# A change to a kernel

A Trainium2 kernel in Tile for eight cores. Each change is traced through the code before it is run; then its result is given, and at the end why.

## The inputs

From the reference program:

~~~python
D_MODEL = 1024
BATCH = 1
SEQ = 512
DEPTH = 1
HEAD_DIM = 64
RWKV_HEADS = 8
RWKV_WIDTH = RWKV_HEADS * HEAD_DIM
ATT_Q_HEADS = 8
ATT_KV_HEADS = 2
ATT_GROUP = ATT_Q_HEADS // ATT_KV_HEADS
ATT_WIDTH = ATT_Q_HEADS * HEAD_DIM
KV_WIDTH = ATT_KV_HEADS * HEAD_DIM
WINDOW = 128
BLOCK = 128
DECAY_LORA = 32
ICLR_LORA = 32
GATE_LORA = 96
D_FF = 2816
N_BRANCH = 2
RMS_EPS = 1e-6
GN_EPS = 64e-5
RWKV_COLS = 3 * RWKV_WIDTH + DECAY_LORA + ICLR_LORA + GATE_LORA
ATT_COLS = ATT_WIDTH + 2 * KV_WIDTH
GATE_COLS = N_BRANCH * D_MODEL
IN_COLS = RWKV_COLS + ATT_COLS + GATE_COLS
kernel_name = "rwkv7_swa_sink_macaron_hybrid"
_first_inputs = setup_float32
_narrow_inputs = setup_float32
~~~

The reference program's inputs, by name, type and shape, before any split over the cores:

~~~text
x: bfloat16 [1, 512, 1024]
ffn1_norm: bfloat16 [1, 1024]
ffn1_w_gate: bfloat16 [1, 1024, 2816]
ffn1_w_up: bfloat16 [1, 1024, 2816]
ffn1_w_down: bfloat16 [1, 2816, 1024]
mix_norm: bfloat16 [1, 1024]
w_in: bfloat16 [1, 1024, 4512]
rwkv_mu: bfloat16 [1, 1696]
rwkv_w0: bfloat16 [1, 512]
rwkv_w_lora_up: bfloat16 [1, 32, 512]
rwkv_a0: bfloat16 [1, 512]
rwkv_a_lora_up: bfloat16 [1, 32, 512]
rwkv_g_lora_up: bfloat16 [1, 96, 512]
rwkv_k_k: bfloat16 [1, 512]
rwkv_k_a: bfloat16 [1, 512]
rwkv_r_k: bfloat16 [1, 8, 64]
rwkv_ln_w: bfloat16 [1, 512]
rwkv_ln_b: bfloat16 [1, 512]
attn_q_norm: bfloat16 [1, 64]
attn_k_norm: bfloat16 [1, 64]
attn_sinks: bfloat16 [1, 8]
w_branch_rwkv: bfloat16 [1, 512, 1024]
w_branch_attn: bfloat16 [1, 512, 1024]
w_out: bfloat16 [1, 1024, 1024]
ffn2_norm: bfloat16 [1, 1024]
ffn2_w_gate: bfloat16 [1, 1024, 2816]
ffn2_w_up: bfloat16 [1, 1024, 2816]
ffn2_w_down: bfloat16 [1, 2816, 1024]
final_norm: bfloat16 [1, 1024]
~~~

## The kernel

This version passes the check below. Parts that the changes do not touch are left out, as marked.

~~~python
import contextlib
from concourse import mybir, bass
RG = [list(range(8))]
BF = mybir.dt.bfloat16
F32 = mybir.dt.float32
U16 = mybir.dt.uint16
ACT = mybir.ActivationFunctionType
OP = mybir.AluOpType
AX = mybir.AxisListType
EXP_SET = "exp_and_others"
D, T, FF, NW = 1024, 512, 352, 800
MT = [(0, 128), (128, 128), (256, 96)]
def input_shard_spec():
    s = ("core_a", "core_b", "hbm")
    spec = {}
    for f in ("ffn1", "ffn2"):
        spec[f + "_w_gate"] = (None, None, s)
        spec[f + "_w_up"] = (None, None, s)
        spec[f + "_w_down"] = (None, s, None)
    for n in ("rwkv_w0", "rwkv_a0", "rwkv_k_k", "rwkv_k_a", "rwkv_ln_w", "rwkv_ln_b", "attn_sinks"):
        spec[n] = (None, s)
    spec["rwkv_r_k"] = (None, s, None)
# ... lines 23 to 25 left out
def kernel(tc, ins, outs):
# ... lines 27 to 29 left out
    V, G = nc.vector, nc.gpsimd
    with tc.sbuf_pool(name="sb", bufs=1) as sb, tc.sbuf_pool(name="tmp", bufs=2) as tp, tc.psum_pool(
        name="psb", bufs=6
    ) as ppb, tc.psum_pool(name="psa", bufs=2) as ppa:
        def bank(name, dt=F32, tag="b"):
            pool = ppb if tag == "b" else ppa
            return pool.tile([128, 512] if dt == F32 else [128, 1024], dt, name=name, tag=tag)
        def late(inst, after):
            tc.add_manual_dep(
                inst.ins, after.ins.name,
                mybir.DependencyInfo(mybir.DependencyClass.Sync, mybir.DependencyReason.DATA), reason="late",
            )
        def const_mask(name, shape, dt, steps):
            t = sb.tile(shape, dt, name=name)
            G.memset(t[:], 1.0)
            for pat, cop, base, cm in steps:
                G.affine_select(
                    out=t[:], in_=t[:], pattern=pat, compare_op=cop, fill=0.0, base=base, channel_multiplier=cm
                )
            return t
        ident = const_mask("ident", [128, 128], BF, [([[-1, 128]], OP.is_equal, 0, 1)])
        ones = sb.tile([128, 128], BF, name="ones")
        V.memset(ones[:], 1.0)
        onew = sb.tile([128, 512], BF, name="onew", tag="f2a")
        V.memset(onew[:], 1.0)
        onef = sb.tile([128, 128], F32, name="onef")
        V.memset(onef[:], 1.0)
        dcol = sb.tile([128, 1], BF, name="dcol")
        V.memset(dcol[:], 1.0 / D)
        avg = sb.tile([128, 1], F32, name="avg")
        V.memset(avg[:], 1.0 / 128)
        mhalf = sb.tile([128, 8], F32, name="mhalf")
        V.memset(mhalf[:], -0.5)
        identf = sb.tile([128, 128], F32, name="identf")
# ... lines 64 to 66 left out
        xt = [sb.tile([128, D], BF, name=f"x{i}", tag=f"x{i}") for i in range(4)]
# ... lines 68 to 70 left out
        def load_ffn(f, after=None):
            ds = []
            for nm in ("gate", "up"):
                t = sb.tile([128, 8, FF], BF, name=f"{f}{nm}", tag=f"w{nm}")
# ... lines 75 to 78 left out
            t = sb.tile([128, 3, D], BF, name=f"{f}down", tag="wdown")
            ds.append(nc.sync.dma_start(t[:, 0:2, :], ins[f"{f}_w_down"][0, 0:256, :].rearrange("(k p) d -> p k d", p=128)))
            ds.append(nc.sync.dma_start(t[0:96, 2, :], ins[f"{f}_w_down"][0, 256:352, :]))
            w[f + "down"] = t
            if after is not None:
                for d in ds:
                    late(d, after)
        rows = sb.tile([32, 128], BF, name="rows")
# ... lines 87 to 95 left out
        xo = sb.tile([64, D], BF, name="xo")
        nc.sync.dma_start(xo[:], ins["x"][0, bass.ds(pid * 64, 64), :])
        win = sb.tile([128, 8, NW], BF, name="win")
        wsrc = ins["w_in"][0].rearrange("(k p) c -> p k c", p=128)
        nc.sync.dma_start(win[:, :, 192:352], wsrc[:, :, 1536:1696])
        for j in range(3):
            nc.sync.dma_start(win[:, :, j * 64 : j * 64 + 64], wsrc[:, :, bass.ds(pid * 64 + j * 512, 64)])
        brow = sb.tile([1, 768], BF, name="brow")
        for j in range(3):
# ... lines 105 to 113 left out
        wza = sb.tile([65, 128], BF, name="wza")
# ... lines 115 to 119 left out
        wgl = sb.tile([96, 64], BF, name="wgl")
        nc.sync.dma_start(wgl[:], ins["rwkv_g_lora_up"][0])
        nc.sync.dma_start(win[:, :, 352:416], wsrc[:, :, bass.ds(pid * 64 + 1696, 64)])
        kvh = nc.sync.snap(pid // 4)
        nc.sync.dma_start(win[:, :, 416:480], wsrc[:, :, bass.ds(kvh * 64 + 2208, 64)])
        nc.sync.dma_start(win[:, :, 480:544], wsrc[:, :, bass.ds(kvh * 64 + 2336, 64)])
        for j in range(2):
            nc.sync.dma_start(
                win[:, :, 544 + j * 128 : 672 + j * 128], wsrc[:, :, bass.ds(pid * 128 + 2464 + j * 1024, 128)]
            )
        frow = sb.tile([1, D], BF, name="frow")
# ... lines 131 to 137 left out
        amask = sb.tile([128, 2, 256], BF, name="amask")
# ... lines 139 to 143 left out
        sel = sb.tile([128, 4, 64], BF, name="sel")
        G.memset(sel[:], 0.0)
        vb, qvb = (sb.tile([128, 4, 128], BF, name=n) for n in ("vb", "qvb"))
        gl = sb.tile([128, 4, 128], F32, name="gl")
        yg = sb.tile([128, 4, 128], BF, name="yg")
# ... lines 149 to 151 left out
        for n in ("LakT", "AT0", "A0", "MrbT", "MrkT"):
            pw_out[n] = sb.tile([128, 4, 128], BF, name=n)
            G.memset(pw_out[n][:], 0.0)
        def bc(ap, n=4):
            return ap.unsqueeze(1).to_broadcast([ap.shape[0], n, ap.shape[1]])
        E_ = mybir.EngineType
        order = tc.manual_schedule(engines={E_.PE, E_.Activation, E_.DVE, E_.Pool})
        order.__enter__()
        selb = sb.tile([128, 16], F32, name="selb")
# ... lines 161 to 163 left out
        pairm = sb.tile([128, 2, 64], F32, name="pairm")
        for h in range(2):
            V.tensor_tensor(pairm[:, h, :], identf[:, 0:64], identf[:, 64:128], OP.add)
        def warm(src, n):
            wu = bank("wu", tag="a")
            for _ in range(n):
                n_ = src.shape[-1]
                mm(wu[:, 0:n_], lhsT=ident[:], rhs=src, start=True, stop=True, skip_group_check=True)
# ... lines 172 to 174 left out
        cols = sb.tile([128, 32], F32, name="cols")
# ... lines 176 to 179 left out
        ss1 = sb.tile([128, 4], F32, name="ss1")
        xps = [bank(f"xps{k}", BF) for k in range(4)]
        for i in range(4):
            junk = tp.tile([128, D], BF, name="junk", tag="j2")
# ... lines 184 to 190 left out
        rs1 = sb.tile([128, 4], F32, name="rs1")
        V.tensor_scalar(ss1[:], ss1[:], 1.0 / D, 1e-6, OP.mult, OP.add)
        G.tensor_tensor(rs1[:], ss1[:], mhalf[:, 0:4], OP.pow)
        xn = [sb.tile([128, 4, T], BF, name=f"xn{h}", tag=f"xe{h}") for h in range(2)]
        for k in range(8):
            src = xps[k // 2][:, (k % 2) * 512 : (k % 2) * 512 + 512]
            if k % 2 == 1:
                act(xn[k // 4][:, k % 4, :], src, ACT.Copy, scale=cols[:, k : k + 1])
            else:
                V.tensor_scalar(xn[k // 4][:, k % 4, :], src, cols[:, k : k + 1], None, OP.mult)
        rb1 = sb.tile([128, T], F32, name="rb1")
        def make_rb1():
            dg1 = sb.tile([128, 4, 128], F32, name="dg1", tag="f2a")
            prb = bank("prb", tag="a")
            for i in range(4):
                V.tensor_scalar(dg1[:, i, :], identf[:], rs1[:, i : i + 1], None, OP.mult)
                mm(prb[:, i * 128 : i * 128 + 128], lhsT=onef[:], rhs=dg1[:, i, :], start=(i == 0), stop=(i == 3))
            act(rb1[:], prb[:], ACT.Copy)
        hs_last = [None]
        def ffn(f, rhs, rb, recv, cc, first=None, khalf=False, after_silu=None):
            ps_, hs, sgs = {}, [], []
            for mi in range(3):
                ps_["gate", mi] = bank(f"pgate{mi}")
            for ks in (range(4), range(4, 8)) if khalf else ():
                for mi, (m0, mn) in enumerate(MT):
                    for k in ks:
                        mm(
                            ps_["gate", mi][0:mn, :], lhsT=w[f + "gate"][:, k, m0 : m0 + mn], rhs=rhs(k),
                            start=(k == 0), stop=(k == 7),
                        )
            for nm in ("gate", "up"):
                for mi, (m0, mn) in enumerate(MT):
# ... lines 223 to 225 left out
                    if nm == "up" or not khalf:
                        for k in range(8):
                            mm(p[0:mn, :], lhsT=w[f + nm][:, k, m0 : m0 + mn], rhs=rhs(k), start=(k == 0), stop=(k == 7))
                    if first is not None:
                        first()
                        first = None
                    if nm == "gate":
                        tg = sb.tile([128, T], F32, name="tg", tag=f"ft{mi}")
# ... lines 234 to 236 left out
                        sgs.append(tg)
                        if mi == 2 and after_silu is not None:
                            after_silu()
                    else:
                        h = sb.tile([128, T], BF, name=f"ffh{mi}")
                        V.tensor_tensor(
                            h[0:mn, :].rearrange("p (i s q) -> p s i q", i=4, s=8),
                            sgs[mi][0:mn, :].rearrange("p (s i q) -> p s i q", i=4, s=8),
                            p[0:mn, :].rearrange("p (s i q) -> p s i q", i=4, s=8), OP.mult,
                        )
                        hs.append(h)
                        hs_last[0] = hs[0]
            for q in range(4):
                part = sb.tile([128, 4, 256], BF, name=f"part{q}")
                pds_ = [bank("pd") for a in range(2)]
                def down(a, mis):
                    for ii in range(2):
                        i = 2 * a + ii
                        for mi in mis:
                            m0, mn = MT[mi]
                            mm(
                                pds_[a][:, ii * 256 : ii * 256 + 256], lhsT=hs[mi][0:mn, i * 128 : i * 128 + 128],
                                rhs=w[f + "down"][0:mn, mi, q * 256 : q * 256 + 256],
                                start=(mi == 0 and ii == 0), stop=True, skip_group_check=True,
                            )
                def evac(a):
                    dst = part[:, 2 * a : 2 * a + 2, :].rearrange("p i d -> p (i d)")
                    if a == 0:
                        V.tensor_copy(dst, pds_[a][:])
                    else:
                        act(dst, pds_[a][:], ACT.Copy)
                if q == 0:
                    for mis in ((0, 1), (2,)):
                        for a in range(2):
                            down(a, mis)
                    evac(0)
                    evac(1)
                else:
                    for a in range(2):
                        down(a, range(3))
                        evac(a)
                inc = cc.remote_dma_broadcast_einops(
                    recv[q][:].rearrange("p i d -> p (i d)"), part[:].rearrange("p i d -> p (i d)"),
                    remote_sem=cc.sems[q], rearrange="R (S q) F -> S (R q) F",
                )
                cc.wait_inc(cc.sems[q], inc, acquire=[recv[q][:]])
        def new_recv(n):
            return [sb.tile([128, 4, 256], BF, name=f"recv{n}{q}", tag=f"recv{q}") for q in range(4)]
        def new_every(n):
            return (
                [sb.tile([128, T, 4], BF, name=f"ev{n}{h}", tag=f"ev{h}" if n == 1 else f"xe{h}") for h in range(2)],
                sb.tile([128, 8, 64], F32, name=f"rbn{n}"),
            )
        recv = new_recv(1)
        ev1, rbm = new_every(1)
        c1s = contextlib.ExitStack()
        c1 = c1s.enter_context(
            tc.collective(replica_groups=RG, shared_outs=[t[:] for t in (*recv, *ev1, rbm)], sems=7)
        )
        ffn("ffn1", lambda k: xn[k // 4][:, k % 4, :], rb1, recv, c1, make_rb1, after_silu=lambda: nc.scalar.preload_act_table_set(EXP_SET))
        rt_ps2 = bank("rt_ps2", BF, "a")
        nc.tensor.transpose(rt_ps2[:, 0:32], rows[:], ident[0:32, 0:32])
        V.tensor_copy(cols[:, 8:32], rt_ps2[:, 8:32])
        icol = sb.tile([128, 2], F32, name="icol")
        V.tensor_scalar(icol[:], cols[:, 24:26], -1.0, 1.0, OP.mult, OP.add)
        ps1 = [bank(f"ps1{h}") for h in range(2)]
        for k in range(8):
            mm(
                ps1[k // 4][:, k % 4 * 64 : k % 4 * 64 + 64], lhsT=xo[:, k * 128 : k * 128 + 128], rhs=ident[0:64, 0:64],
                start=(k % 4 == 0), stop=True, skip_group_check=True,
            )
        hb_last = [None]
        def send_half(cc, s0, ps, half, gcol, ev, sq):
            pv = ps[half][:, 0:256].rearrange("p (k t) -> p k t", k=4)
            hb = sb.tile([128, 64, 4], BF, name=f"hb{half}")
            V.tensor_tensor(
                hb[:].rearrange("p t k -> p k t"), pv,
                cols[:, gcol + half * 4 : gcol + half * 4 + 4].unsqueeze(2).to_broadcast([128, 4, 64]), OP.mult,
            )
            inc = cc.remote_dma_broadcast_einops(
                ev[half][:].rearrange("p (r t) k -> p r (t k)", r=8), hb[:].rearrange("p t k -> p (t k)"),
                remote_sem=cc.sems[s0 + half], repeat="R p f -> S p R f",
            )
            cc.wait_inc(cc.sems[s0 + half], inc, acquire=[ev[half][:]])
            hb_last[0] = hb
            act(sq[:, half * 4 : half * 4 + 4, :], pv, ACT.Square)
        def send_rstd(cc, s0, sq, rb, mid, pre=None):
            pm = bank("pm", tag="a")
            for k in range(8):
                mm(pm[0:64, 0:1], lhsT=sq[:, k, :], rhs=dcol[:], start=(k == 0), stop=(k == 7))
            if pre is not None:
                pre()
            rs = sb.tile([64, 1], F32, name="rs")
            V.tensor_scalar(rs[:], pm[0:64, 0:1], 1e-6, None, OP.add)
            G.tensor_tensor(rs[:], rs[:], mhalf[0:64, 0:1], OP.pow)
            dg = sb.tile([64, 64], F32, name="dg")
            V.tensor_scalar(dg[:], identf[0:64, 0:64], rs[:], None, OP.mult)
            pr_ = bank("prb2", tag="a")
            mm(pr_[:, 0:64], lhsT=onef[0:64, :], rhs=dg[:], start=True, stop=True)
            mid()
            rl = sb.tile([128, 64], F32, name="rl")
            V.tensor_copy(rl[:], pr_[:, 0:64])
            inc = cc.remote_dma_broadcast_einops(
                rb[:], rl[:], remote_sem=cc.sems[s0 + 2], repeat="R p f -> S p R f"
            )
            cc.wait_inc(cc.sems[s0 + 2], inc, acquire=[rb[:]])
        pb1 = bank("pb1", tag="b")
        mm(pb1[:], lhsT=ones[0:1, :], rhs=brow[:, 0:512], start=True, stop=True)
        bcv = sb.tile([128, 512], BF, name="bcv")
        act(bcv[:], pb1[:], ACT.Copy)
        pb2 = bank("pb2", tag="b")
        mm(pb2[:, 0:129], lhsT=ones[0:1, :], rhs=brow[:, 512:641], start=True, stop=True)
        bcl = sb.tile([128, 129], F32, name="bcl")
        act(bcl[:], pb2[:, 0:129], ACT.Copy)
        MU, KK, KA, RK, QN, KN = (bcv[:, a:b] for a, b in ((0, 192), (192, 256), (256, 320), (320, 384), (384, 448), (448, 512)))
        fnb = sb.tile([128, 512], BF, name="fnb")
        pb3 = bank("pb3", tag="b")
        for hh in range(2):
            mm(
                pb3[hh * 64 : hh * 64 + 64, :], lhsT=ones[0:1, 0:64], rhs=frow[:, hh * 512 : hh * 512 + 512],
                start=True, stop=True,
            )
        act(fnb[:], pb3[:], ACT.Copy)
        x1f = sb.tile([128, 512], F32, name="x1f")
        sq1 = sb.tile([128, 8, 64], BF, name="sq", tag="sq")
        def sum_shard(q):
            for e in range(2):
                o = ps1[q // 2][:, (2 * q + e) % 4 * 64 : (2 * q + e) % 4 * 64 + 64]
                for i in range(4):
                    mm(o, lhsT=recv[q][:, i, e * 128 : e * 128 + 128], rhs=sel[:, i, :], start=False, stop=True, skip_group_check=True)
        def htok(k, i):
            return ev1[k // 4][:, i * 128 : i * 128 + 128, k % 4]
        def hall(k):
            return ev1[k // 4][:, :, k % 4]
        def t4(name, dt=BF):
            return sb.tile([128, 4, 64], dt, name=name)
        def b4(ap):
            return ap.unsqueeze(2).to_broadcast([128, 4, 64])
        def flat(t):
            return t[:].rearrange("p a b -> p (a b)")
        def gate_mm(p, j, ks):
            for k in ks:
                mm(p[:], lhsT=win[:, k, 544 + j * 128 : 672 + j * 128], rhs=hall(k), start=(k == 0), stop=(k == 7))
        def pl1_mm(ks):
            for k in ks:
                mm(pl1[0:64, :], lhsT=win[:, k, 192:256], rhs=hall(k), start=(k == 0), stop=(k == 7))
        def prk_mm(j, ks):
            for ii in range(2):
                for k in ks:
                    mm(
                        prk[j][:, ii * 192 : ii * 192 + 192], lhsT=htok(k, 2 * j + ii), rhs=win[:, k, 0:192],
                        start=(k == 0 and ii == 0), stop=True, skip_group_check=True,
                    )
        shp1 = sb.tile([64, T + 1], F32, name="shp1")
        lt = sb.tile([65, T], BF, name="lt")
        G.memset(lt[64:65, :], 1.0)
        G.memset(shp1[:, 0:1], 0.0)
        sum_shard(0)
        sum_shard(1)
        send_half(c1, 4, ps1, 0, 8, ev1, sq1)
        sum_shard(2)
        sum_shard(3)
        send_half(c1, 4, ps1, 1, 8, ev1, sq1)
        warm(win[:, 0, 0:512], 4)
        pl1 = bank("pl1")
        prk = [bank(f"prk{j}") for j in range(2)]
        def first_half():
            pl1_mm(range(2, 4))
        def before():
            warm(win[:, 0, 0:512], 3)
            pl1_mm(range(2))
        send_rstd(c1, 4, sq1, rbm, first_half, before)
        c1s.close()
        snk8 = sb.tile([128, 1], F32, name="snk8")
        V.tensor_scalar(snk8[:], bcl[:, 128:129], 8.0, None, OP.mult)
        qkn = sb.tile([64, 1], F32, name="qkn")
        V.tensor_tensor(qkn[:], cols[0:64, 26:27], cols[0:64, 27:28], OP.mult)
        for h in range(2):
            act(x1f[:, h * 256 : h * 256 + 256], ps1[h][:, 0:256], ACT.Copy)
        gsrc = sb.tile([128, 2, 8, 64], BF, name="gsrc", tag="frow")
        gall = [sb.tile([128, 8, 64], BF, name=f"gall{j}") for j in range(2)]
        yAll = sb.tile([128, 8, 64], BF, name="yAll")
        yRll = sb.tile([128, 8, 64], BF, name="yRll")
        ev2, rb2 = new_every(2)
        ycc = contextlib.ExitStack()
        cy = ycc.enter_context(
            tc.collective(
                replica_groups=RG, shared_outs=[gall[0][:], gall[1][:], yAll[:], yRll[:], ev2[0][:], ev2[1][:], rb2[:]], sems=7
            )
        )
        def a2a(n, dst, src):
            inc = cy.remote_dma_broadcast_einops(dst, src, remote_sem=cy.sems[n], rearrange="R P S F -> S P R F")
            cy.wait_inc(cy.sems[n], inc, acquire=[dst])
        rbf = rbm[:].rearrange("p r t -> p (r t)")
        rt = sb.tile([128, 4], F32, name="rt")
        sho1 = sb.tile([64, T], F32, name="sho1", tag="x0")
        pm_ = sb.tile([128, 4, 192], BF, name="pmu", tag="brow")
        rkv = sb.tile([128, 4, 192], F32, name="rkv")
        def prk_src(i):
            return prk[i // 2][:, (i % 2) * 192 : (i % 2) * 192 + 192]
        pl1_mm(range(4, 8))
        prk_mm(0, range(8))
        prt = bank("prt", tag="a")
        for i in range(4):
            mm(prt[:, i : i + 1], lhsT=rbf[:, i * 128 : i * 128 + 128], rhs=avg[:], start=(i == 0), stop=(i == 3))
        prk_mm(1, range(8))
        V.tensor_tensor(shp1[:, 1 : T + 1], pl1[0:64, :], rbf[0:64, :], OP.mult)
        act(sho1[:], shp1[:, 0:T], ACT.Copy, scale=cols[0:64, 24:25])
        gate_inst = V.tensor_copy(rt[:], prt[:, 0:4])
        rtq = sb.tile([128, 4], F32, name="rtq")
        V.scalar_tensor_tensor(sho1[:], shp1[:, 1 : T + 1], icol[0:64, 0:1], sho1[:], OP.mult, OP.add)
        act(lt[0:32, :], sho1[0:32, :], ACT.Tanh)
        V.tensor_copy(lt[32:64, :], sho1[32:64, :])
        for i in range(4):
            V.scalar_tensor_tensor(pm_[:, i, :], prk_src(i), rt[:, i : i + 1], MU, OP.mult, OP.mult)
        pqk = [None, None]
        def qk_mm(j, iis=(0, 1)):
            if 0 in iis:
                pqk[j] = bank(f"pqk{j}", tag="a")
            for ii in iis:
                for k in range(8):
                    mm(
                        pqk[j][:, ii * 192 : ii * 192 + 192], lhsT=htok(k, 2 * j + ii), rhs=win[:, k, 352:544],
                        start=(k == 0), stop=(k == 7),
                    )
        shp2 = sb.tile([96, T + 1], F32, name="shp2")
        sho2 = sb.tile([96, T], F32, name="sho2", tag="x2")
        G.memset(shp2[:, 0:1], 0.0)
        pza = bank("pza")
        for i in range(4):
            mm(pza[:, i * 128 : i * 128 + 128], lhsT=lt[:, i * 128 : i * 128 + 128], rhs=wza[:], start=(i == 0), stop=(i == 3))
        pds = []
        for j in range(2):
            pd_ = bank("pds")
            pds.append(pd_)
            mm(pd_[:, 0:384], lhsT=dsh[:], rhs=pm_[:, 2 * j : 2 * j + 2, :].rearrange("p a b -> p (a b)"), start=True, stop=False)
            if j == 0:
                mm(pd_[:, 192:384], lhsT=esh[:], rhs=pm_[:, 0, :], start=False, stop=True)
            else:
                mm(pd_[:, 0:384], lhsT=esh[:], rhs=pm_[:, 1:3, :].rearrange("p a b -> p (a b)"), start=False, stop=True)
        th = sb.tile([128, 4, 128], F32, name="th", tag="f2a")
        act(flat(th), pza[:], ACT.Tanh, scale=0.5)
        for i in range(4):
            act(rkv[:, i, :], prk_src(i), ACT.Copy, scale=rt[:, i : i + 1])
        lw = t4("lw")
        CW = -0.5 * 0.6065306597126334
        V.tensor_scalar(lw[:], th[:, :, 0:64], 1.0, CW, OP.add, OP.mult)
        aa = t4("aa", F32)
        V.tensor_scalar(aa[:], th[:, :, 64:128], 1.0, 0.5, OP.add, OP.mult)
        lwf = flat(lw)
        pc1 = bank("pc1")
        mm(pc1[:, 0:256], lhsT=up_s[:], rhs=lwf, start=True, stop=True)
        mm(pc1[:, 256:512], lhsT=up_i[:], rhs=lwf, start=True, stop=True)
        pc2 = bank("pc2")
        mm(pc2[:, 0:256], lhsT=lo_s[:], rhs=lwf, start=True, stop=True)
        mm(pc2[0:64, 256:512], lhsT=ones[:, 0:64], rhs=lwf, start=True, stop=True)
        pl2 = bank("pl2", tag="a")
        for k in range(8):
            mm(pl2[0:96, :], lhsT=win[:, k, 256:352], rhs=hall(k), start=(k == 0), stop=(k == 7))
        qk_mm(0)
        for j in range(2):
            V.tensor_tensor(
                rkv[:, 2 * j : 2 * j + 2, :], rkv[:, 2 * j : 2 * j + 2, :], pds[j][:, 0:384].rearrange("p (a b) -> p a b", a=2), OP.add
            )
        r_, k_, v_ = rkv[:, :, 0:64], rkv[:, :, 64:128], rkv[:, :, 128:192]
        kkr = t4("kkr", F32)
        V.tensor_tensor(kkr[:], k_, bc(KK), OP.mult)
        E2 = sb.tile([128, 2, 4, 64], BF, name="E2")
        act(E2[:].rearrange("p c a b -> p (c a b)"), pc1[:], ACT.Exp)
        kq = t4("kq", F32)
        act(kq[:], kkr[:], ACT.Square)
        En = t4("En")
        act(flat(En), pc1[:, 256:512], ACT.Exp, scale=-1.0)
        act(shp2[:, 1 : T + 1], pl2[0:96, :], ACT.Copy)
        Ex, Ei = E2[:, 0, :, :], E2[:, 1, :, :]
        kss = sb.tile([128, 4], F32, name="kss")
        ta = t4("ta", F32)
        G.tensor_scalar(ta[:], aa[:], -1.0, None, OP.add)
        G.tensor_tensor(ta[:], ta[:], bc(KA), OP.mult)
        V.tensor_reduce(kss[:], kq[:], AX.X, OP.add)
        V.tensor_scalar(kss[:], kss[:], 1e-24, None, OP.max)
        kin = sb.tile([128, 4], F32, name="kin")
        TR1 = sb.tile([128, 4, 128], BF, name="TR1")
        TR2 = sb.tile([128, 4, 192], BF, name="TR2")
        G.tensor_tensor(TR1[:, :, 64:128], r_, Ei, OP.mult)
        G.tensor_tensor(kin[:], kss[:], mhalf[:, 0:4], OP.pow)
        G.tensor_tensor(shp2[:, 1 : T + 1], shp2[:, 1 : T + 1], rbf[0:96, :], OP.mult)
        qkv = sb.tile([128, 4, 192], F32, name="qkv")
        qsq = sb.tile([128, 4, 128], F32, name="qsq", tag="part2")
        qf = sb.tile([128, 4, 2], F32, name="qf")
        def qk_raw(j):
            act(qsq[:, 2 * j : 2 * j + 2, :], pqk[j][:, 0:384].rearrange("p (a b) -> p a b", a=2)[:, :, 0:128], ACT.Square)
            act(qkv[:, 2 * j : 2 * j + 2, :].rearrange("p a b -> p (a b)"), pqk[j][:, 0:384], ACT.Copy)
        Er = t4("Er")
        act(flat(Er), pc2[:, 0:256], ACT.Exp)
        Pc = sb.tile([64, 2, 64], F32, name="Pc")
        act(flat(Pc), pc2[0:64, 320:448], ACT.Exp)
        k2 = t4("k2", F32)
        V.scalar_tensor_tensor(k2[:], ta[:], 1.0, k_, OP.add, OP.mult)
        e1 = t4("e1", F32)
        bbr = t4("bbr", F32)
        e2 = t4("e2", F32)
        V.scalar_tensor_tensor(e1[:], kkr[:], -1.0, Ex, OP.mult, OP.mult)
        V.tensor_tensor(bbr[:], kkr[:], aa[:], OP.mult)
        V.tensor_tensor(e2[:], bbr[:], En[:], OP.mult)
        V.tensor_tensor(TR2[:, :, 64:128], k2[:], En[:], OP.mult)
        V.tensor_tensor(TR1[:, :, 0:64], e1[:], b4(kin[:]), OP.mult)
        V.tensor_tensor(TR2[:, :, 0:64], e2[:], b4(kin[:]), OP.mult)
        act(sho2[:], shp2[:, 0:T], ACT.Copy, scale=cols[0:96, 25:26])
        act(TR2[:, :, 128:192], TR2[:, :, 0:64], ACT.Copy)
        Kh, Bh = t4("Kh"), t4("Bh")
        dP = sb.tile([64, 2, 64], F32, name="dP")
        rkk = t4("rkk", F32)
        G.tensor_tensor(Kh[:], k2[:], Er[:], OP.mult)
        G.tensor_tensor(rkk[:], r_, k2[:], OP.mult)
        G.tensor_tensor(rkk[:], rkk[:], bc(RK), OP.mult)
        G.tensor_tensor(Bh[:], bbr[:], Er[:], OP.mult)
        G.tensor_tensor(Bh[:], Bh[:], b4(kin[:]), OP.mult)
        G.tensor_tensor(dP[:], Pc[:], bc(ident[0:64, 0:64], 2), OP.mult)
        V.scalar_tensor_tensor(rtq[:], rt[:], 1.0 / 64, rt[:], OP.mult, OP.mult)
        vm = sb.tile([128, 4], F32, name="vm")
        V.tensor_reduce(vm[:], v_, AX.X, OP.add)
        V.tensor_scalar(vm[:], vm[:], 1.0 / 64, None, OP.mult)
        vc = t4("vc")
        V.tensor_tensor(vc[:], v_, b4(vm[:]), OP.subtract)
        pts = [bank(f"pt{j}", BF) for j in range(3)]
        Ts = [
            sb.tile([128, 4, 128], BF, name=f"T{j}", **({"tag": "x1"} if j == 0 else {})) for j in range(3)
# ... lines 565 to 576 left out
        bon = sb.tile([128, 4], F32, name="bon")
# ... lines 578 to 580 left out
        def pair_mm(lhs, rhs, sl):
            p = bank("pw")
            for i in range(4):
                mm(p[:, i * 128 : i * 128 + 128], lhsT=lhs[sl, i, :], rhs=rhs[sl, i, :], start=True, stop=True)
            return p
        def pair_mask(p, mask, name):
            o = pw_out[name]
            V.copy_predicated(o[:], bc(mask[:].bitcast(U16)), p[:].rearrange("p (a b) -> p a b", a=4))
            return o
# ... lines 590 to 593 left out
        AT = pair_mask(pAT, up_s, "AT0")
        A = pair_mask(pA0, lo_s, "A0")
# ... lines 596 to 600 left out
        gths = [sb.tile([128, T], F32, name=f"gth{j}", tag=f"ft{j}") for j in range(2)]
        X = sb.tile([128, 4, 128], BF, name="X")
# ... lines 603 to 608 left out
        def cp(eng, o, i):
            if eng == "a":
                act(o, i, ACT.Copy)
            else:
                V.tensor_copy(o, i)
        qkT = sb.tile([64, 2, T], BF, name="qkT", tag="x3")
        pqt = [None, None]
        def qk_transpose(c, src):
            pqt[c] = bank("pqt", BF, "a")
            for i in range(4):
                nc.tensor.transpose(pqt[c][0:64, i * 128 : i * 128 + 128], src[:, i, :], ident[:])
        def qk_evac(c):
            if c == 0:
                act(qkT[:, 0, :], pqt[0][0:64, 0:512], ACT.Copy, scale=qkn[:])
            else:
                act(qkT[:, 1, :], pqt[1][0:64, 0:512], ACT.Copy)
        pscs = [None, None]
        def scores(j, iis=(0, 1)):
            if 0 in iis:
                pscs[j] = bank("psc", tag="a")
            psc = pscs[j]
            for ii in iis:
                i = 2 * j + ii
                mm(psc[:, ii * 256 : ii * 256 + 256], lhsT=ident[:], rhs=amask[:, int(i == 0), :], start=(ii == 0), stop=True, skip_group_check=True)
                c0 = 128 if i == 0 else 0
                mm(
                    psc[:, ii * 256 + c0 : ii * 256 + 256], lhsT=qkT[:, 0, i * 128 : i * 128 + 128],
                    rhs=qkT[:, 1, i * 128 - 128 + c0 : i * 128 + 128], start=False, stop=True, skip_group_check=True,
                )
        mx = sb.tile([128, 4], F32, name="mx")
        nmx = sb.tile([128, 4], F32, name="nmx")
        pr = sb.tile([128, 4, 256], BF, name="pr", tag="xo")
        den = sb.tile([128, 4], F32, name="den")
        esk = sb.tile([128, 4], F32, name="esk")
        def row_max(j, iis=(0, 1)):
            for ii in iis:
                i = 2 * j + ii
                V.tensor_reduce(mx[:, i : i + 1], pscs[j][:, ii * 256 : ii * 256 + 256], AX.X, OP.max)
            if 1 in iis:
                js = slice(2 * j, 2 * j + 2)
                V.tensor_scalar(nmx[:, js], mx[:, js], snk8[:], -0.125, OP.max, OP.mult)
        def exps(j, iis=(0, 1)):
            for i in (2 * j + ii for ii in iis):
                act(pr[:, i, :], pscs[j][:, i % 2 * 256 : i % 2 * 256 + 256], ACT.Exp, bias=nmx[:, i : i + 1], scale=0.125, accum_out=den[:, i : i + 1])
        def probs():
            act(esk[:], nmx[:], ACT.Exp, bias=bcl[:, 128:129])
            V.tensor_tensor(den[:], den[:], esk[:], OP.add)
            V.reciprocal(den[:], den[:])
        prT = sb.tile([128, 4, 2, 128], BF, name="prT", tag="recv1")
        yA = sb.tile([128, 8, 64], BF, name="yA")
# ... lines 659 to 684 left out
        def qk_norm():
            rt2 = rt[:].unsqueeze(2).to_broadcast([128, 4, 2])
            V.tensor_reduce(qf[:], qsq[:].rearrange("p a (c b) -> p a c b", c=2), AX.X, OP.add)
            V.tensor_tensor(qf[:], qf[:], rtq[:].unsqueeze(2).to_broadcast([128, 4, 2]), OP.mult)
            V.tensor_scalar(qf[:], qf[:], 1e-6, None, OP.add)
            qff = qf[:].rearrange("p a c -> p (a c)")
            G.tensor_tensor(qff, qff, mhalf[:, 0:8], OP.pow)
        def qk_scale():
            rt2 = rt[:].unsqueeze(2).to_broadcast([128, 4, 2])
            V.tensor_tensor(qf[:], qf[:], rt2, OP.mult)
            G.tensor_tensor(kb[:], qkv[:, :, 64:128], qf[:, :, 1:2].to_broadcast([128, 4, 64]), OP.mult)
            G.tensor_tensor(qraw[:], qkv[:, :, 0:64], qf[:, :, 0:1].to_broadcast([128, 4, 64]), OP.mult)
            G.tensor_tensor(vb[:, :, bass.ds(gpar * 64, 64)], qkv[:, :, 128:192], b4(rt[:]), OP.mult)
        yR = sb.tile([128, 8, 64], BF, name="yR")
        sgb = sb.tile([96, T], BF, name="sgb")
        gt, qv = t4("gt", F32), t4("qv", F32)
        for lev in range(7):
            cur, xbs, nx = [(t_[1], t_[2], t_[3]) for t_ in st], [], []
            for s in range(2):
                _, ATs, As = cur[s]
                na = None
                if lev < 6:
                    na = bank("na")
                    for ii in range(2):
                        mm(na[:, ii * 128 : ii * 128 + 128], lhsT=As[:, ii, :], rhs=ATs[:, ii, :], start=True, stop=True)
                if lev < 5:
                    for ii in range(2):
                        mm(na[:, 256 + ii * 128 : 384 + ii * 128], lhsT=ATs[:, ii, :], rhs=As[:, ii, :], start=True, stop=True)
                nx.append(na)
            if lev == 0:
                for s in range(2):
                    for ii in range(2):
                        i = 2 * s + ii
                        mm(st[s][1][:, ii, 64:128], lhsT=LakT[:, i, :], rhs=vc[:, i, :], start=False, stop=True, skip_group_check=True)
            for s in range(2):
                xb = tp.tile([128, 2, 128], BF, name="xb", tag=f"xb{s}")
                xbs.append(xb)
                if lev < 6:
                    nxt = tp.tile([128, 4, 128], BF, name="nxt", tag=f"nxt{s}")
                    st[s][2], st[s][3] = nxt[:, 0:2, :], nxt[:, 2:4, :]
                    w_ = 512 if lev < 5 else 256
                    if s == 0:
                        cp("a", flat(nxt)[:, 0:w_], nx[s][:, 0:w_])
                cp("va"[s] if lev in (1, 2, 3) else "av"[s] if lev == 6 else "v", flat(xb), st[s][0][:, 0:256])
                if lev < 6 and s == 1:
                    cp("a", flat(nxt)[:, 0:w_], nx[s][:, 0:w_])
# ... lines 731 to 751 left out
            for s in range(2):
                pxv, ATs, _ = cur[s]
                for ii in range(2):
                    mm(pxv[:, ii, :], lhsT=ATs[:, ii, :], rhs=xbs[s][:, ii, :], start=False, stop=True, skip_group_check=True)
            if lev == 0:
                qk_norm()
# ... lines 758 to 781 left out
        W = lambda i: X[:, i, 0:64]
        Z = lambda i: X[:, i, 64:128]
        pG = bank("pG")
        GT = sb.tile([64, 2, 64], F32, name="GT")
# ... lines 786 to 790 left out
        S = sb.tile([64, 3, 64], F32, name="S")
        Sb = sb.tile([64, 3, 64], BF, name="Sb")
        def state(c):
            o = pH[0:64, c * 64 : c * 64 + 64]
            mm(o, lhsT=GT[:, c - 1, :], rhs=S[:, c - 1, :], start=False, stop=True, skip_group_check=True)
            if c < 2:
                V.tensor_copy(S[:, c, :], o)
                V.tensor_copy(Sb[:, c, :], S[:, c, :])
            else:
                V.tensor_copy(Sb[:, c, :], o)
        V.tensor_copy(S[:, 0, :], pH[0:64, 0:64])
# ... lines 802 to 804 left out
        pYs, yrs = [], sb.tile([128, 4], F32, name="yrs")
        ysq, yss = t4("ysq", F32), sb.tile([128, 4], F32, name="yss")
        def y_bank(i):
            return pYs[max(i - 1, 0)][:, (i == 1) * 64 : (i == 1) * 64 + 64]
        def y_start(i):
            if i != 1:
                pYs.append(bank("pY"))
            y = y_bank(i)
            mm(y, lhsT=MrkT[:, i, :], rhs=vc[:, i, :], start=(i != 1), stop=True, skip_group_check=True)
            mm(y, lhsT=MrbT[:, i, :], rhs=Z(i), start=False, stop=True, skip_group_check=True)
        def y_state(i):
            mm(y_bank(i), lhsT=QT[:, i, :], rhs=Sb[:, i - 1, :], start=False, stop=True, skip_group_check=True)
        def y_sq(i):
            act(ysq[:, i, :], y_bank(i), ACT.Square, accum_out=yss[:, i : i + 1])
        def y_pow(a, b):
            V.tensor_scalar(yss[:, a:b], yss[:, a:b], 1.0 / 64, 64e-5, OP.mult, OP.add)
            G.tensor_tensor(yrs[:, a:b], yss[:, a:b], mhalf[:, a:b], OP.pow)
        def y_gain(i):
            o = yg[:, i, :].rearrange("p (e c) -> p e c", e=2)
            V.tensor_tensor(o, bc(y_bank(i), 2), gl[:, i, :].rearrange("p (e c) -> p e c", e=2), OP.mult)
        def send_gate(j):
            act(gsrc[:, j], gths[j][:].rearrange("p (s t) -> p s t", s=8), ACT.Tanh, scale=0.5)
            a2a(j and 3, gall[j][:], gsrc[:, j])
        QT = sb.tile([64, 4, 128], BF, name="QT")
# ... lines 829 to 847 left out
        y_sq(3)
        exps(0, (0,))
        y_pow(0, 3)
        y_pow(3, 4)
        exps(0, (1,))
        gate_mm(pgt[1], 1, range(1, 4))
        exps(1)
        for i in range(4):
            y_gain(i)
        pyt = [bank(f"pyt{h}") for h in range(2)]
        dgy = sb.tile([128, 4, 128], BF, name="dgy")
        for i in range(4):
            V.tensor_scalar(dgy[:, i, :], ident[:], yrs[:, i : i + 1], None, OP.mult)
            o = pyt[i // 2][:, i % 2 * 128 : i % 2 * 128 + 128]
            mm(o, lhsT=qvb[:, i, :], rhs=ident[:], start=(i % 2 == 0), stop=True, skip_group_check=True)
        for i in range(4):
            o = pyt[i // 2][:, i % 2 * 128 : i % 2 * 128 + 128]
            mm(o, lhsT=yg[:, i, :], rhs=dgy[:, i, :], start=False, stop=True, skip_group_check=True)
        probs()
        yRf = yR[:].rearrange("p a b -> p (a b)")
        act(yRf[:, 0:256], pyt[0][:, 0:256], ACT.Copy, scale=0.5)
        act(yRf[:, 256:512], pyt[1][:, 0:256], ACT.Copy, scale=0.5)
        for i in range(4):
            V.tensor_scalar(pr[:, i, :], pr[:, i, :], den[:, i : i + 1], None, OP.mult)
        a2a(2, yRll[:], yR[:])
        gate_mm(pgt[1], 1, range(4, 8))
        V.tensor_tensor(gths[1][:], pgt[1][:], rbf, OP.mult)
        attend()
        a2a(1, yAll[:], yA[:])
        wb = [sb.tile([128, 4, D], BF, name=f"wb{j}") for j in range(2)]
        for j, n in enumerate(("w_branch_rwkv", "w_branch_attn")):
            late(nc.sync.dma_start(wb[j][:], ins[n][0].rearrange("(j p) d -> p j d", p=128)), gate_inst)
        wo = sb.tile([128, 8, D], BF, name="wo")
        late(nc.sync.dma_start(wo[:], ins["w_out"][0].rearrange("(k p) d -> p k d", p=128)), gate_inst)
        load_ffn("ffn2", gate_inst)
        pA = [bank(f"pA{h}", tag="a") for h in range(2)]
        pR = bank("pR")
        yps = [sb.tile([128, 4, 64], BF, name=f"yp{j}") for j in range(2)]
        def pair_sum(j, y):
            v = y[:].rearrange("p (j e) t -> p j e t", e=2)
            V.tensor_tensor(yps[j][:], v[:, :, 0, :], v[:, :, 1, :], OP.add)
        def branch(p, j, dts, d0=0):
            for dt in dts:
                for r in range(4):
                    mm(
                        p[:, (dt - d0) * 64 : (dt - d0) * 64 + 64], lhsT=wb[j][:, r, dt * 128 : dt * 128 + 128], rhs=yps[j][:, r, :],
                        start=(dt == d0 and r == 0), stop=True, skip_group_check=True,
                    )
        def gated(p, j, half, name, c0=None):
            c0 = half * 256 if c0 is None else c0
            m = sb.tile([128, 4, 64], BF, name=f"{name}{half}")
            V.scalar_tensor_tensor(
                m[:], gall[j][:, half * 4 : half * 4 + 4, :], 1.0,
                p[:, c0 : c0 + 256].rearrange("p (k t) -> p k t", k=4), OP.add, OP.mult,
            )
            return m
        def proj_out(ms, ks, dts):
            for k in ks:
                for dt in dts:
                    mm(
                        ps2[dt // 4][:, dt % 4 * 64 : dt % 4 * 64 + 64], lhsT=wo[:, k, dt * 128 : dt * 128 + 128], rhs=ms[k // 4][:, k % 4, :],
                        start=False, stop=True, skip_group_check=True,
                    )
        pair_sum(0, yRll)
        branch(pR, 0, range(8))
        ps2 = [bank(f"ps2{h}") for h in range(2)]
        for h in range(2):
            mm(ps2[h][:, 0:256], lhsT=identf[:], rhs=x1f[:, h * 256 : h * 256 + 256], start=True, stop=True, skip_group_check=True)
        mR = [gated(pR, 0, h, "mR") for h in range(2)]
        pair_sum(1, yAll)
        mA = []
        for h in range(2):
            branch(pA[h], 1, range(4 * h, 4 * h + 4), 4 * h)
            m = gated(pA[h], 1, h, "mA", 0)
            V.tensor_tensor(m[:], m[:], mR[h][:], OP.add)
            mA.append(m)
        proj_out(mA, range(4), range(8))
        x2f = sb.tile([128, 512], F32, name="x2f", tag="x1f")
        sq2 = sb.tile([128, 8, 64], BF, name="sq2", tag="sq")
        for half in range(2):
            proj_out(mA, range(4, 8), range(4 * half, 4 * half + 4))
            send_half(cy, 4, ps2, half, 16, ev2, sq2)
        for h in range(2):
            act(x2f[:, h * 256 : h * 256 + 256], ps2[h][:, 0:256], ACT.Copy)
        x3 = []
        def residual():
            x3.extend(bank(f"x3{c}", tag="a") for c in range(2))
            for c in range(2):
                for h in range(2):
                    for j in range(2):
                        dt = 4 * h + 2 * c + j
                        mm(
                            x3[c][h * 64 : h * 64 + 64, j * 128 : j * 128 + 128], lhsT=x2f[:, dt * 64 : dt * 64 + 64], rhs=identf[:],
                            start=(j == 0), stop=True, skip_group_check=True,
                        )
        warm(win[:, 0, 0:512], 6)
        send_rstd(cy, 4, sq2, rb2, residual)
        ycc.close()
        recv2 = new_recv(2)
        oall = [sb.tile([128, 8, 256], BF, name=f"oall{h}", tag=f"ev{h}") for h in range(2)]
        c2s = contextlib.ExitStack()
        c2 = c2s.enter_context(tc.collective(replica_groups=RG, shared_outs=[t[:] for t in (*recv2, *oall)], sems=6))
        ffn("ffn2", lambda k: ev2[k // 4][:, :, k % 4], rb2[:].rearrange("p r t -> p (r t)"), recv2, c2, khalf=True)
        fss = sb.tile([128, 2], F32, name="fss")
        for q in (0, 1, 2, 3):
            hp = q // 2 * 64
            for i in range(4):
                mm(
                    x3[q % 2][hp : hp + 64, 0:256], lhsT=sel[:, i, :], rhs=recv2[q][:, i, :],
                    start=False, stop=True, skip_group_check=True,
                )
            if q >= 2:
                fj = tp.tile([128, 256], F32, name="fj", tag="j2")
                act(fj[:], x3[q % 2][:, 0:256], ACT.Square, accum_out=fss[:, q - 2 : q - 1])
        pf = bank("pf")
        for c in range(2):
            mm(pf[:, 0:1], lhsT=pairm[:].rearrange("p a b -> p (a b)"), rhs=fss[:, c : c + 1], start=(c == 0), stop=(c == 1))
        fr = sb.tile([128, 1], F32, name="fr")
        V.tensor_scalar(fr[:], pf[:, 0:1], 1.0 / D, 1e-6, OP.mult, OP.add)
        G.tensor_tensor(fr[:], fr[:], mhalf[:, 0:1], OP.pow)
        ob = sb.tile([128, 512], BF, name="ob")
        odst = outs[0][0].rearrange("(r p) (h c x) -> h c p r x", p=64, h=2, c=2)
        for c in range(2):
            cs = slice(c * 256, c * 256 + 256)
            V.scalar_tensor_tensor(ob[:, cs], x3[c][:, 0:256], fr[:], fnb[:, cs], OP.mult, OP.mult)
            inc = c2.remote_dma_broadcast_einops(oall[c][:], ob[:, cs], remote_sem=c2.sems[4 + c], repeat="R p f -> S p R f")
            c2.wait_inc(c2.sems[4 + c], inc, acquire=[oall[c][:]])
        c2s.close()
        for c in range(2):
            for h in range(2):
                (nc.sync if h else nc.scalar).dma_start(odst[h, c], oall[c][h * 64 : h * 64 + 64])
        order.__exit__(None, None, None)
~~~

## The check

Each version is built for the chip and then run in the instruction-level simulator with its race detector on. The run must end, and the outputs must be finite and agree with the reference within bounds. A version can fail by a data race, a semaphore race, a deadlock, NaN or inf, wrong values, a read of memory that it has not written, or a refusal by the build. The simulator fills memory that was never written with NaN and refuses most reads of bytes that still belong to an earlier tile. Tile gives a tile its slot at its first write; tiles of one tag take their slots in the order in which the code first writes them, while other ready work may be reordered; a deadlock over slots is found when the kernel is built.

## Change 1, to the kernel above

~~~diff
--- before.py
+++ after.py
@@ -331,7 +331,7 @@
             G.tensor_tensor(rs[:], rs[:], mhalf[0:64, 0:1], OP.pow)
             dg = sb.tile([64, 64], F32, name="dg")
             V.tensor_scalar(dg[:], identf[0:64, 0:64], rs[:], None, OP.mult)
-            pr_ = bank("prb2", tag="a")
+            pr_ = bank("prb2", tag="a" if cc is c1 else "b")
             mm(pr_[:, 0:64], lhsT=onef[0:64, :], rhs=dg[:], start=True, stop=True)
             mid()
             rl = sb.tile([128, 64], F32, name="rl")
@@ -380,8 +380,8 @@
         def pl1_mm(ks):
             for k in ks:
                 mm(pl1[0:64, :], lhsT=win[:, k, 192:256], rhs=hall(k), start=(k == 0), stop=(k == 7))
-        def prk_mm(j, ks):
-            for ii in range(2):
+        def prk_mm(j, ks, iis=(0, 1)):
+            for ii in iis:
                 for k in ks:
                     mm(
                         prk[j][:, ii * 192 : ii * 192 + 192], lhsT=htok(k, 2 * j + ii), rhs=win[:, k, 0:192],
@@ -439,16 +439,14 @@
         prt = bank("prt", tag="a")
         for i in range(4):
             mm(prt[:, i : i + 1], lhsT=rbf[:, i * 128 : i * 128 + 128], rhs=avg[:], start=(i == 0), stop=(i == 3))
-        prk_mm(1, range(8))
+        prk_mm(1, range(8), (0,))
         V.tensor_tensor(shp1[:, 1 : T + 1], pl1[0:64, :], rbf[0:64, :], OP.mult)
         act(sho1[:], shp1[:, 0:T], ACT.Copy, scale=cols[0:64, 24:25])
-        gate_inst = V.tensor_copy(rt[:], prt[:, 0:4])
-        rtq = sb.tile([128, 4], F32, name="rtq")
         V.scalar_tensor_tensor(sho1[:], shp1[:, 1 : T + 1], icol[0:64, 0:1], sho1[:], OP.mult, OP.add)
         act(lt[0:32, :], sho1[0:32, :], ACT.Tanh)
         V.tensor_copy(lt[32:64, :], sho1[32:64, :])
-        for i in range(4):
-            V.scalar_tensor_tensor(pm_[:, i, :], prk_src(i), rt[:, i : i + 1], MU, OP.mult, OP.mult)
+        gate_inst = V.tensor_copy(rt[:], prt[:, 0:4])
+        rtq = sb.tile([128, 4], F32, name="rtq")
         pqk = [None, None]
         def qk_mm(j, iis=(0, 1)):
             if 0 in iis:
@@ -465,6 +463,9 @@
         pza = bank("pza")
         for i in range(4):
             mm(pza[:, i * 128 : i * 128 + 128], lhsT=lt[:, i * 128 : i * 128 + 128], rhs=wza[:], start=(i == 0), stop=(i == 3))
+        prk_mm(1, range(8), (1,))
+        for i in range(4):
+            V.scalar_tensor_tensor(pm_[:, i, :], prk_src(i), rt[:, i : i + 1], MU, OP.mult, OP.mult)
         pds = []
         for j in range(2):
             pd_ = bank("pds")
@@ -940,8 +941,8 @@
                             x3[c][h * 64 : h * 64 + 64, j * 128 : j * 128 + 128], lhsT=x2f[:, dt * 64 : dt * 64 + 64], rhs=identf[:],
                             start=(j == 0), stop=True, skip_group_check=True,
                         )
-        warm(win[:, 0, 0:512], 6)
-        send_rstd(cy, 4, sq2, rb2, residual)
+        warm(win[:, 0, 0:512], 4)
+        send_rstd(cy, 4, sq2, rb2, lambda: None, residual)
         ycc.close()
         recv2 = new_recv(2)
         oall = [sb.tile([128, 8, 256], BF, name=f"oall{h}", tag=f"ev{h}") for h in range(2)]
~~~

### Trace

1. The hunks in order.
 - Hunk 1: `pr_` in `send_rstd` keeps tag "a" when `cc is c1` and takes tag "b" (6 banks) otherwise.
 - Hunk 2: `prk_mm` gains `iis=(0, 1)`.
 - Hunk 3: the `prk_mm(1, ...)` call there does only `ii=0`. `gate_inst`/`rt`/`rtq` move below the `lt` writes, and the `pm_` loop leaves this place.
 - Hunk 4: `prk_mm(1, range(8), (1,))` and the `pm_` loop now stand after the `pza` matmuls.
 - Hunk 5: `warm` goes from 6 to 4. `residual` becomes `pre` instead of `mid`, so the two `x3` banks (tag "a") are first written before `pr_`.

2. Hunk 1, names. Does `c1` exist when the expression runs? `c1 = c1s.enter_context(` precedes the definition of `send_rstd`. The first call passes `c1` and gives "a"; the second passes `cy` and gives "b". `bank` selects `ppb` for "b" with the same [128, 512] F32 shape, one bank. The call is legal.

3. Hunks 2 and 3, accumulation in `prk[1]`. The flag is `start=(k == 0 and ii == 0)`.
 - Call `(0,)`: k=0 starts over columns 0:192, and k=1..7 add.
 - Call `(1,)`: k=0 has start False on columns 192:384, and k=1..7 add. `htok(k, 3)` is the right token block.
 - Does k=0 of `ii=1` overwrite? The Trainium skill's PSUM page says that the starting matmul clears the written-bits of the whole 2 KiB bank in the quadrants it writes. All four quadrants are written, since M is 128. Columns 192:384 therefore have clear bits, and the first touch overwrites them.
 - Could something between the calls set those bits? The intervening matmuls write `pza` only, and that is another live tile of tag "b" in its own bank. The sums are unchanged.

4. Does anything read `prk[1]` between its two halves? The readers are `prk_src(i)` for i=2,3, in the `pm_` loop and the `rkv` activations. Both now stand after `prk_mm(1, range(8), (1,))`. For i=2 the read is columns 0:192, while PE writes 192:384 of the same bank. The tracker serializes any same-bank pair of two engines within one tile, so the DVE read waits for the last matmul. No bank conflict is left there.

5. The moved read of `rt`. Writer: `gate_inst = V.tensor_copy(rt[:], prt[:, 0:4])`. Operations now ahead of it are the `shp1` product, the `sho1` activation (`scale=cols[0:64, 24:25]`), the `sho1` combination (`icol`), the tanh and the copy into `lt`. None reads `rt`. The first readers are the `pm_` loop and later `act(rkv..., scale=rt...)`, both after the copy. `rtq` is written later still, by the `scalar_tensor_tensor` with 1.0 / 64. `gate_inst` is used by `late(...)` only after `a2a(1, yAll...)`, so the name is bound. The dependency merely fires a little later.

6. New queue order around `pza`; is there a cycle?
 - PE: `pl1_mm(4..7)`, `prk_mm(0)`, `prt`, `prk_mm(1,(0,))`, `pza` four times, `prk_mm(1,(1,))`, `pds`.
 - DVE: `shp1`, `sho1`, `lt[32:64]`, `rt`, `pm_` four times.
 - ACT: `sho1`, tanh into `lt`, then `th`.
 `pza` waits for `lt`, which needs `pl1` only, and that is earlier on PE. `prk_mm(1,(1,))` waits for nothing from DVE's `pm_`. `pm_` i=2 waits for that matmul, and `pds` waits for `pm_`. Every wait points to earlier work, so there is no cycle.

7. Tag "b" slots here. First writes: `pl1`, `prk0`, `prk1`, `pza`, `pds0`, `pds1`, then `pc1`, `pc2`. The order is as before, because `prk1` is still first touched by `ii=0` ahead of `pza`. Six tiles fit six slots. `ps1` is last read by the `x1f` copies, issued before this stretch. `pc1` can take `pl1`'s slot after the `shp1` product, and `pc2` can take `pza`'s after `th`. Neither release waits for later PE work.

8. DVE neighbours. The new adjacency is `lt[32:64]` copy, `rt` copy, `pm_`. The first two have one input each. `pm_` takes one PSUM tensor, SBUF `MU` and scalar `rt`, all starting at partition 0. `sho1` has both SBUF inputs at partition 0. No instruction has two SBUF tensor inputs in different quadrants, so the Vector hang condition is not met, and there is one PSUM tensor input at most.

9. Hunk 5, tag "a". First writes: `pA0`, `pA1`, `wu`, `pm`, `x30`, `x31`, on two slots. `wu` and `pm` take the slots of `pA0` and `pA1`, which `gated` has read earlier. `x30` takes `wu`'s slot; `wu` has no reader, and both are full-row (K=128) writes on one in-order PE queue.
 `x31` needs `pm`'s slot, whose reader `V.tensor_scalar(rs[:], pm[0:64, 0:1], ...)` is written after `pre()`. Is that a slot deadlock? That read is on DVE and waits only for the eight `pm` matmuls, which precede `x30` on PE. PE stalls at `x31` until DVE passes, and DVE needs nothing from `x31`. The earlier version had the same form, with `x31` against `prb2`, whose reader came after `mid()`. There is no cycle.

10. `pr_` under tag "b". PE: `pm`, `x30`, `x31`, `pr_`, then ffn2. `pr_` needs `dg`, which comes from `rs` and the Pool `pow`, and those need only `pm`. For a slot, the recent "b" tiles are `pR` and two `ps2`. `pR` is read by `mR`; `ps2` is read by `send_half` and the `x2f` copies, all earlier on their queues. Older tiles are finished.
 The matmul has K=64, its neighbours K=128. Could it overlap a K=128 write in its bank? The "b" holders that remain in view have DVE or ACT readers, and a slot is handed on after all accessors finish. The next holder likewise waits for `V.tensor_copy(rl[:], pr_[:, 0:64])`. This closes.

11. ffn2 on six "b" slots: three `pgate`, then the up banks (their allocation lines are left out), then `pd`. `pr_` is released by `rl`, which depends on nothing in ffn2. `x3` keeps both "a" slots to the end, as earlier. No printed later line asks for tag "a"; the ffn lines that are left out are unchanged.

12. `residual` inputs and result. `x2f` is fully written by two activations before `warm`. `x3` is appended before ffn2 and the final loop. Each half of each bank starts at j=0 with 64 partitions, two whole quadrants, so the halves do not clear each other. `mid()` is now an empty lambda. `sems[6]` and its wait are untouched, and a shorter warm removes no wait.

13. Weighing. No fault was found in the dependencies, slots, flags or values. The riskiest new access is `x31` taking `pm`'s bank before the code line that reads `pm`. It is closed by `V.tensor_scalar(rs[:], pm[0:64, 0:1], 1e-6, None, OP.add)`, which sits on another engine and depends only on earlier matmuls. The split of `prk[1]` is second and closes by the bank-wide clear. The forecast is that the version passes.

Verdict before the run: it passes the check (chance of passing: 90 in 100).

### Result

The version passed the check.

## Why change 1 passed

A near version deadlocked:

~~~text
concourse.bass_interp.DeadlockException: Deadlock detected!
Tile prb2_1424 (needed by I-1425, InstMatmult from kernel.py::335) is waiting for a slot of tag 'a' of pool 'psa' (bufs=2); all of that tag's slots are held by x30_1409, x31_1410.
If the tiles on a line above must be live at the same time, raise bufs= for their tag or give some of them another tag.
Core 0, ins I-1427, InstTensorCopy from kernel.py::338 deadlocked waiting for instruction I-1425, InstMatmult from kernel.py::335 to complete in instruction I-1427
[cut]
~~~

From that version to this one:

~~~diff
--- before.py
+++ after.py
@@ -332,5 +332,5 @@
             dg = sb.tile([64, 64], F32, name="dg")
             V.tensor_scalar(dg[:], identf[0:64, 0:64], rs[:], None, OP.mult)
-            pr_ = bank("prb2", tag="a")
+            pr_ = bank("prb2", tag="a" if cc is c1 else "b")
             mm(pr_[:, 0:64], lhsT=onef[0:64, :], rhs=dg[:], start=True, stop=True)
             mid()
~~~

The place most likely to break is the slot count of tag "a" (`bufs=2`). With `residual` passed as `pre`, both `x3` banks are first written before `pr_`, and they stay in use until the last `scalar_tensor_tensor` reads `x3[c]` into `ob`. Until that read tag "a" has no slot to give.

The near version differs in one line: `pr_ = bank("prb2", tag="a")`. Its message says so directly: `prb2_1424` waits for a slot of tag 'a', and all are held by `x30_1409` and `x31_1410`. The `rl` copy, I-1427, waits for the matmul I-1425. The cycle follows from the code: `rl` feeds the `rb2` broadcast, ffn2 needs that data, and the final `x3` reads that would free a slot come after ffn2.

Here `tag="a" if cc is c1 else "b"` sends the second call to the six-slot pool, whose earlier holders `pR` and `ps2` have readers already issued. Previously `residual` ran as `mid`, after `pr_` had its slot, so `x31` merely waited for the `rl` copy.

Moving `prk_mm(1, range(8), (1,))` is sound: the `ii=0` start clears the written-bits of the whole bank, which the skill's PSUM page states, so columns 192:384 are overwritten on first touch.

On a chip. No chip run of this version is shown, and a pass in the simulator leaves that open.

The trace in hindsight. The forecast was right. Steps 10 and 11 decided it: `pr_` has a tag "b" slot whose release needs nothing from ffn2, while `x3` keeps both "a" slots to the end. Step 9 rightly closed `x31` waiting for `pm`, whose reader needs only earlier matmuls. The pass settles the build's view of the slot order and the simulator's view of the split `prk[1]`.

Recounted: six tag "b" tiles from `pl1` to `pds1` on six slots, as step 7 says; Step 13 ranked `x31` on `pm`'s bank as riskiest, though the near run shows that the tag of `pr_` was the line that mattered. Step 11 rested partly on the left-out ffn lines for the up banks.

To carry over. When a change first writes long-lived PSUM tiles earlier, count the slots of their tag and check that every later tile of that tag can get one without waiting for work that itself depends on that tile.
